# A change to a kernel

A Trainium2 kernel in raw Bass. Each change is traced through the code before it is run; then its result is given, and at the end why.

## The inputs

From the reference program:

~~~python
D_MODEL = 1024
BATCH = 1
SEQ = 256
DEPTH = 1
DEC_BATCH = 8
DEC_SEQ = 1
PAST_LEN = 2048
PAGE_SIZE = 128
N_HEADS = 8
HEAD_DIM = 64
ATTN_WIDTH = N_HEADS * HEAD_DIM
CONV_CH = D_MODEL // 2
CONV_WIDTH = 31
MOBA_BLOCK = 256
MOBA_TOPK = 3
Q_CHUNK = 16
D_FF = ((8 * D_MODEL // 3 + 255) // 256) * 256
EPS = 1e-6
NEG = -1e30
kernel_name = 'moba_conformer_hybrid_step'
_drawn_inputs = setup_inputs
def setup_inputs(seed: int = 0) -> dict:
    key = jax.random.key(seed)
    ks = jax.random.split(key, 24)
    f32 = jnp.float32
    n_pages = PAST_LEN // PAGE_SIZE
    n_used = DEC_BATCH * n_pages
    n_phys = n_used + max(1, n_used // 4)
    nrm = lambda k, shape, s: jax.random.normal(k, shape, f32) * s
    page_table = jax.random.permutation(ks[0], n_phys)[:n_used].reshape(DEC_BATCH, n_pages).astype(jnp.int32)
    w_in_cols = 3 * ATTN_WIDTH + 2 * CONV_CH + 2 * D_MODEL
    return {
        'x_prompt': nrm(ks[1], (BATCH, SEQ, D_MODEL), 1.0),
        'x_sample': nrm(ks[2], (DEC_BATCH, DEC_SEQ, D_MODEL), 1.0),
        'cache_k': nrm(ks[3], (n_phys, PAGE_SIZE, N_HEADS, HEAD_DIM), 1.0),
        'cache_v': nrm(ks[4], (n_phys, PAGE_SIZE, N_HEADS, HEAD_DIM), 1.0),
        'state_conv': nrm(ks[5], (DEC_BATCH, CONV_WIDTH - 1, CONV_CH), 0.5),
        'page_table': page_table,
        'c_prompt': nrm(ks[6], (BATCH, D_MODEL), 1.0),
        'c_sample': nrm(ks[7], (DEC_BATCH, D_MODEL), 1.0),
        'w_ada': nrm(ks[8], (D_MODEL, 6 * D_MODEL), 0.5 * D_MODEL ** -0.5),
        'b_ada': nrm(ks[9], (6 * D_MODEL,), 0.01),
        'g_norm1': 1.0 + nrm(ks[10], (D_MODEL,), 0.02),
        'w_in': nrm(ks[11], (D_MODEL, w_in_cols), D_MODEL ** -0.5),
        'g_q': 1.0 + nrm(ks[12], (HEAD_DIM,), 0.02),
        'g_k': 1.0 + nrm(ks[13], (HEAD_DIM,), 0.02),
        'w_attn_proj': nrm(ks[14], (ATTN_WIDTH, D_MODEL), ATTN_WIDTH ** -0.5),
        'w_dwconv': nrm(ks[15], (CONV_WIDTH, 1, CONV_CH), CONV_WIDTH ** -0.5),
        'b_dwconv': nrm(ks[16], (CONV_CH,), 0.01),
        'g_conv_ln': 1.0 + nrm(ks[17], (CONV_CH,), 0.02),
        'b_conv_ln': nrm(ks[18], (CONV_CH,), 0.01),
        'w_conv_proj': nrm(ks[19], (CONV_CH, D_MODEL), CONV_CH ** -0.5),
        'w_out': nrm(ks[20], (D_MODEL, D_MODEL), D_MODEL ** -0.5),
        'g_norm2': 1.0 + nrm(ks[21], (D_MODEL,), 0.02),
        'w_ffn_in': nrm(ks[22], (D_MODEL, 2 * D_FF), D_MODEL ** -0.5),
        'w_ffn_out': nrm(ks[23], (D_FF, D_MODEL), D_FF ** -0.5),
    }
def setup_inputs(seed=0):
    import zlib
    import numpy as np
    out = dict(_drawn_inputs(seed))
    spreads = {}
    factors = {'b_ada': 2.866,
     'g_norm1': 2.821,
     'g_q': 18.507,
     'g_k': 7.813,
     'b_dwconv': 8.0,
     'g_conv_ln': 23.495,
     'b_conv_ln': 48.583,
     'g_norm2': 8.0}
    for name, (base, spread) in spreads.items():
        noise = np.random.default_rng([zlib.crc32(name.encode()), seed]).standard_normal(out[name].shape)
        drawn = base * np.exp(spread * noise) if base else spread * noise
        out[name] = __import__('jax').numpy.asarray(drawn.astype(out[name].dtype))
    for name, factor in factors.items():
        out[name] = (out[name] * factor).astype(out[name].dtype)
    return out
~~~

## The kernel

This version passes the check below. Parts that the changes do not touch are left out, as marked.

~~~python
from contextlib import ExitStack
# ... lines 2 to 7 stand in the diff
AX = mybir.AxisListType
P = 128
D = 1024
KD = D // P
S = 256
B = 8
R = S + B
H, DH = 8, 64
A = H * DH
AT = A // P
C = 512
CT = C // P
TAPS = 31
DFF = 2816
FT = DFF // P
PG = 16
CH = 4
PC = PG // CH
NB = 8
TOPK = 3
PAST = PG * P
# ... lines 29 to 32 left out
SLOT = 4096
RING = 3
PAIRS = B // 2
V_ADA, V_G1, V_G2, V_BDW, V_GLN, V_BLN, V_GQ, V_GK, V_ROWS = 0, 48, 56, 64, 68, 72, 76, 77, 78
SLOTS = (["ada0", "ada1", "ada2", "ada3", "q", "k", "v", "glu"]
         + [f"{kind}{b}" for b in range(B) for kind in ("mix", "mod")]
         + ["conv", "attn", "out0", "out1"] + [f"fin{n}" for n in range(FT // 2)] + [f"fout{n}" for n in range(KD)])
FILLS = ([f"x{t}" for t in range(8)] + ["c", "ada0", "ss1", "ada1", "vec", "adt0", "ada2", "adt1", "ada3", "adt2", "adt3"]
         + [f"q{t}" for t in range(4)] + [f"sqq{t}" for t in range(4)]
         + ["k0", "k1", "k2", "qs", "k3"] + [f"sqk{t}" for t in range(4)]
         + [f"v{t}" for t in range(4)] + ["kn0", "kn1", "ks", "so", "vn0", "vn1", "vs", "a0", "b0"]
         + ["st0", "st1", "st2", "st3"])
for _b in range(B):
    FILLS += [f"g{2 * _b}", f"ada{4 + _b}", f"g{2 * _b + 1}"]
    if _b == B - 1:
        FILLS += ["ct", "lnm"]
    FILLS.append(f"adt{4 + _b}")
    if _b < B - 2:
        FILLS.append(f"{'ab'[_b % 2]}{_b // 2 + 1}")
FILLS += (["lnv"] + [f"cp{t}" for t in range(8)] + [f"ap{t}" for t in range(8)]
          + [f"o{t}" for t in range(8)] + [f"f{n}" for n in range(2 * FT)]
          + [f"y{t}" for t in range(5)] + ["y00", "y10", "y20"] + [f"y{t}" for t in range(5, 8)] + ["y01", "y11", "y21"])
NUMBER = {name: n for n, name in enumerate(FILLS)}
LAST_FILL = {"q": "q3", "k": "k3", "v": "v3", "glu": "b0", "conv": "cp7", "attn": "ap7", "out0": "o3", "out1": "o7"}
LAST_FILL.update({f"ada{n}": f"ada{n}" for n in range(4)})
for _b in range(B):
    LAST_FILL[f"mix{_b}"] = f"{'ab'[_b % 2]}{_b // 2 + 1}" if _b < B - 2 else f"g{2 * _b + 1}"
# ... lines 60 to 65 stand in the diff
            y_prompt, y_sample, k_prompt, v_prompt, conv_prompt, k_sample, v_sample, conv_sample):
# ... lines 67 to 89 stand in the diff
        ident = sb("ident", [P, P])
        ones = sb("ones", [P, P])
        halves = sb("halves", [P, P])
        distm = sb("distm", [P, 384])
        slopes = sb("slopes", [P, H])
        dists = sb("dists", [P, PG])
        alib = sb("alib", [P, PG, H])
        lower = sb("lower", [P, NB, NB])
        vt = sb("vt", [P, V_ROWS + TAPS * CT])
        vec = vt[:, 0:V_ROWS]
        taps = vt[:, V_ROWS:].rearrange("p (t c) -> p t c", c=CT)
        modT = sb("modT", [P, 48, B + 1])
        cT = sb("cT", [P, KD, 32])
        gs = sb("gs", [P, KD, B + 1])
        sall = sb("sall", [P, 2, PG, H])
        s1 = sb("s1", [P, PG + 1, H])
        sown = sb("sown", [P, B, H])
        ppad = sb("ppad", [P, PG, 32])
        pvm = sb("pvm", [P, A])
        headof = sb("headof", [P, H])
        mrow = sb("mrow", [P, 2, P])
        eps = sb("eps", [P, 1])
        diag = sb("diag", [H, PG, H])
        gate = sb("gate", [H, NB])
        cmp1 = sb("cmp1", [H, NB, NB])
        cmp2 = sb("cmp2", [H, NB, NB])
        pen = sb("pen", [H, NB, 2, H])
        tiny = sb("tiny", [P, 64])
        m1, nmx, dg, es, rinv, own = (tiny[:, 0:8], tiny[0:H, 8:9], tiny[0:H, 16:24], tiny[:, 24:32],
                                      tiny[:, 32:40], tiny[:, 40:44])
# ... lines 120 to 133 stand in the diff
        rstd = prT[:, 0:R]
        soq = gates[0:B, 6, 0:2 * B * H].rearrange("p (t n) -> p t n", t=2)
        roots = [gates[:, 12 + t, :] for t in range(4)]
        lnf = kring[:, 0, 0:R]
        lnsq = kring[:, 1:4, :].rearrange("p a n -> p (a n)")[:, 0:CT * R].rearrange("p (t r) -> p t r", r=R)
        tmp2 = cvT
        sq = gates[:, 0:8, :]
        acc = [pb("acc0"), pb("acc1")]
        qbc = [pb("qbc0"), pb("qbc1")]
        chain = pb("chain")
# ... lines 144 to 146 left out
        vec_in, x_in, c_in, st_in, pt_in = sem("vec_in"), sem("x_in"), sem("c_in"), sem("st_in"), sem("pt_in")
        w_full = [sem(f"w_full{n}") for n in range(RING)]
        k_full = [sem(f"k_full{n}") for n in range(CH)]
        v_full = [sem(f"v_full{n}") for n in range(CH)]
        k_used, v_used = sem("k_used"), sem("v_used")
        consts = sem("consts")
        pool_step = sem("pool_step")
        acc_full = sem("acc_full")
        acc_free = [sem("acc_free0"), sem("acc_free1")]
        act_step, dve_step = sem("act_step"), sem("dve_step")
        c_silu, x_sq, h_ready, x_gone = sem("c_silu"), sem("x_sq"), sem("h_ready"), sem("x_gone")
        sq_ready, q_ready, k_ready = sem("sq_ready"), sem("q_ready"), sem("k_ready")
        so_ready, u_ready, nat_ready = sem("so_ready"), sem("u_ready"), sem("nat_ready")
        qsel_ready, qbc_ready = sem("qsel_ready"), sem("qbc_ready")
        scored = sem("scored")
        gs_ready, pen_ready, mask_ready, bias_ready = sem("gs_ready"), sem("pen_ready"), sem("mask_ready"), sem("bias_ready")
        m1_ready, m1t_ready, dg_ready, mb_ready = sem("m1_ready"), sem("m1t_ready"), sem("dg_ready"), sem("mb_ready")
        s2_ready, e_ready, es_ready, tot_ready = sem("s2_ready"), sem("e_ready"), sem("es_ready"), sem("tot_ready")
        p_ready, pvm_ready, pv_ready, o_ready = sem("p_ready"), sem("pvm_ready"), sem("pv_ready"), sem("o_ready")
        st_ready = sem("st_ready")
        ps_ready, pb_ready, pe_ready, pn_ready = sem("ps_ready"), sem("pb_ready"), sem("pe_ready"), sem("pn_ready")
        pt_ready, pc_ready, po_ready, pp_ready = sem("pt_ready"), sem("pc_ready"), sem("po_ready"), sem("pp_ready")
# ... lines 169 to 174 stand in the diff
        def when_full(eng, name):
            eng.wait_ge(acc_full, NUMBER[name] + 1)
            return acc[NUMBER[name] % 2]
        def freed(ins, name):
# ... lines 179 to 184 stand in the diff
                eng.dma_start(ring[:, g, :], cache[bass.ds(page, 1)].rearrange("o p h d -> p (o h d)"))\
                    .then_inc(full[c], 16)
        @block.sync
        def _(sp):
            for t in range(2):
                sp.dma_start(xn[:, t, :], x_prompt[0, t * P:(t + 1) * P, :]).then_inc(x_in, 16)
            sp.dma_start(xn[0:B, 2, :], x_sample[:, 0, :]).then_inc(x_in, 16)
            sp.dma_start(pages[:, :], page_table.rearrange("(o b) p -> o (b p)", o=1)).then_inc(pt_in, 16)
            def load(name):
# ... lines 194 to 200 stand in the diff
                    return w[:, c0:c0 + n_].rearrange("(k p) n -> p k n", p=P)
                glu0 = 3 * A
                if kind == "ada":
                    parts = [(full, cols(w_ada, 512 * num, 512))]
                elif kind == "mod":
                    parts = [(full, cols(w_ada, 512 * (4 + num), 512))]
                elif kind in ("q", "k", "v"):
                    parts = [(full, cols(w_in, A * "qkv".index(kind), A))]
                elif kind == "glu":
                    parts = [(full[:, :, 0:P], cols(w_in, glu0, P)), (full[:, :, P:2 * P], cols(w_in, glu0 + C, P))]
                elif kind == "mix":
                    parts = [(full[:, :, 0:2 * P], cols(w_in, glu0 + 2 * C + 2 * P * num, 2 * P))]
                    if num < B - 2:
                        parts.append((full[:, :, 2 * P:3 * P], cols(w_in, glu0 + C * (num % 2) + P * (num // 2 + 1), P)))
                elif kind in ("conv", "attn"):
                    w = w_conv_proj if kind == "conv" else w_attn_proj
                    parts = [(dst.rearrange("p (k n) -> p k n", k=4), w.rearrange("(k p) n -> p k n", p=P))]
                elif kind == "out":
                    parts = [(full, cols(w_out, 512 * num, 512))]
                elif kind == "fin":
                    c0 = 256 * num
                    parts = [(full[:, :, 0:256], cols(w_ffn_in, c0, 256)),
                             (full[:, :, 256:512], cols(w_ffn_in, DFF + c0, 256))]
                else:
                    parts = [(dst[:, 0:FT * P].rearrange("p (k n) -> p k n", k=FT), cols(w_ffn_out, P * num, P))]
                if len(parts) == 1:
                    (d, s), half = parts[0], parts[0][0].shape[1] // 2
                    parts = [(d[:, 0:half, :], s[:, 0:half, :]), (d[:, half:, :], s[:, half:, :])]
                for d, s in parts:
                    sp.dma_start(d, s).then_inc(w_full[n % RING], 16)
            def load_k(b, c):
                if b >= 1:
                    sp.wait_ge(k_used, 2 * (CH * (b - 1) + c + 1))
                load_pages(sp, kring, cache_k, k_full, b, c)
# ... lines 235 to 239 left out
            sp.wait_ge(pt_in, 16)
# ... lines 241 to 268 left out
            for e in range(2):
                for t in range(3):
                    wait_freed(sp, f"y{t}{e}")
                    half = slice(512 * e, 512 * e + 512)
                    dst = y_prompt[0, t * P:(t + 1) * P, half] if t < 2 else y_sample[:, 0, half]
                    sp.dma_start(dst, yn[0:dst.shape[0], t, half]).then_inc(stored, 16)
            sp.wait_ge(stored, 16 * 15)
        @block.gpsimd
        def _(pool):
            steps = [0]
            def step(ins):
                steps[0] += 1
                ins.then_inc(pool_step, 1)
                pool.wait_ge(pool_step, steps[0])
            g = nc.gpsimd
            step(g.memset(ident[:, :], 0.0))
            g.affine_select(out=ident[:, :], in_=ident[:, :], compare_op=ALU.not_equal, fill=1.0,
                            base=0, pattern=[[-1, P]], channel_multiplier=1).then_inc(consts, 1)
# ... lines 287 to 308 left out
            step(g.affine_select(out=distm[:, 0:P], in_=distm[:, 0:P], compare_op=ALU.is_ge, fill=FAR,
                                 base=0, pattern=[[-1, P]], channel_multiplier=1))
            step(g.affine_select(out=distm[:, P:384], in_=distm[:, P:384], compare_op=ALU.is_ge, fill=FAR,
                                 base=P, pattern=[[-1, 2 * P]], channel_multiplier=1))
# ... lines 313 to 319 left out
            step(g.affine_select(out=lower[:, :, :], in_=lower[:, :, :], compare_op=ALU.is_gt, fill=0.0,
                                 base=0, pattern=[[1, NB], [-1, NB]], channel_multiplier=0))
# ... lines 322 to 327 left out
            g.memset(u[:, :, 0:TAPS - 1], 0.0).then_inc(consts, 1)
            pool.wait_ge(pt_in, 16)
            pool.wait_ge(acc_full, NUMBER["q3"] + 1)
            for b in range(B):
                for c in range(CH):
                    if b >= 1:
                        pool.wait_ge(v_used, CH * (b - 1) + c + 1)
                    load_pages(pool, vring, cache_v, v_full, b, c)
        @block.scalar
        def _(act):
            steps = [0]
            def step(ins):
                steps[0] += 1
                ins.then_inc(act_step, 1)
                act.wait_ge(act_step, steps[0])
            def func(out, in_, f, **kw):
                return nc.scalar.activation(out, in_, f, **kw)
# ... lines 345 to 347 left out
            func(cn, cn, ACT.Silu).then_inc(c_silu, 1)
# ... lines 349 to 358 left out
            act.dma_start(conv_sample[:, 0:TAPS - 2, :], state_conv[:, 1:TAPS - 1, :]).then_inc(stored, 16)
            for n in range(4):
# ... lines 361 to 365 left out
                if n >= 2:
                    act.wait_ge(acc_full, NUMBER[f"adt{n - 2}"] + 1)
                mod_rows(f"ada{n}", n % 2)
            def raw(name, t):
# ... lines 370 to 373 left out
                if name != "v":
                    wait_freed(act, f"{name}{t}")
                    if n_sq >= 4:
                        act.wait_ge(acc_full, NUMBER[f"sqq{n_sq - 4}"] + 1)
                    func(tmp2[:, n_sq % 4, :], dst, ACT.Square).then_inc(sq_ready, 1)
# ... lines 379 to 402 left out
            def glu(name, t):
                bank = when_full(act, f"{name}{t}")
                if name == "a":
                    freed(func(u[:, t, TAPS - 1:], bank[:, 0:R], ACT.Copy), f"a{t}")
                else:
                    freed(func(cvT[:, t, :], bank[:, 0:R], ACT.Sigmoid), f"b{t}")
# ... lines 409 to 412 left out
            for t in range(2):
                act.dma_start(v_prompt[0, t * P:(t + 1) * P].rearrange("p h d -> p (h d)"), vnat[:, t, :]).then_inc(stored, 16)
                act.dma_start(k_prompt[0, t * P:(t + 1) * P].rearrange("p h d -> p (h d)"), knat[:, t, :]).then_inc(stored, 16)
            act.dma_start(k_sample.rearrange("b o h d -> b (o h d)"), skv[:, 0, :]).then_inc(stored, 16)
            act.dma_start(v_sample.rearrange("b o h d -> b (o h d)"), skv[:, 1, :]).then_inc(stored, 16)
            def gate(n):
                bank = when_full(act, f"g{n}")
                freed(func(gates[:, n, :], bank[:, 0:R], ACT.Sigmoid), f"g{n}")
            for b in range(B):
                i, j = b // 2, b % 2
                act.wait_ge(pb_ready, b + 1)
                for t, (c0, c1) in enumerate(((0, P), (P, 384))):
                    func(pr[:, c0:c1], pr[:, c0:c1], ACT.Exp, bias=pmx[:, t:t + 1],
                         accum_out=psum_[:, t:t + 1]).then_inc(pe_ready, 1)
                act.wait_ge(pt_ready, b + 1)
                act.wait_ge(pp_ready, b)
                func(prT[:, :], psT[:, 0:384], ACT.Copy).then_inc(pc_ready, 1)
                act.wait_ge(s2_ready, b + 1)
                func(s1[:, :, :], s1[:, :, :], ACT.Exp).then_inc(e_ready, 1)
                gate(2 * b)
                mod_rows(f"ada{4 + b}", j)
                gate(2 * b + 1)
# ... lines 435 to 440 stand in the diff
                func(oT[DH * j:DH * j + DH, i, 0:S], psO[DH * j:DH * j + DH, 0:S], ACT.Copy).then_inc(po_ready, 1)
                if b < B - 2:
                    glu("ab"[j], i + 1)
            root("lnv", C, lnf)
            act.wait_ge(ln_s, 1)
# ... lines 446 to 463 stand in the diff
                    bank = when_full(act, f"y{t}{e}")
                    freed(func(yn[0:rows, t, 512 * e:512 * e + 512], bank[0:rows, :], ACT.Copy), f"y{t}{e}")
        @block.vector
        def _(dve):
            v = nc.vector
            steps = [0]
            def step(ins):
                steps[0] += 1
                ins.then_inc(dve_step, 1)
                dve.wait_ge(dve_step, steps[0])
            for t in range(KD):
                bank = when_full(dve, f"x{t}")
                freed(v.tensor_copy(xT[:, t, :], bank[:, 0:R]), f"x{t}")
            wait_freed(dve, "x7")
            wait_freed(dve, "x6")
            v.tensor_tensor(hT[:, :, :], xT[:, :, :], xT[:, :, :], ALU.mult).then_inc(x_sq, 1)
            def row_factors(name):
                wait_freed(dve, name)
                step(v.reciprocal(rstd, rstd))
            def modulation(n):
                bank = when_full(dve, f"adt{n}")
                ins = v.tensor_tensor(modT[:, 4 * n:4 * n + 4, :],
# ... lines 486 to 488 left out
                freed(ins, f"adt{n}")
            def norm_scale(g_row, scale):
                step(v.tensor_scalar(gs[:, :, :], modT[:, scale:scale + KD, :], 1.0, None, ALU.add))
                step(v.tensor_tensor(gs[:, :, :], gs[:, :, :],
                                     vec[:, g_row:g_row + KD].unsqueeze(2).to_broadcast([P, KD, B + 1]), ALU.mult))
            def norm(g_row, shift, scale, out_sem):
                norm_scale(g_row, scale)
                step(v.tensor_tensor(hT[:, :, S:R], hT[:, :, S:R], gs[:, :, 1:B + 1], ALU.mult))
                step(v.tensor_tensor(hT[:, :, S:R], hT[:, :, S:R], modT[:, shift:shift + KD, 1:B + 1], ALU.add))
                for t in range(KD):
                    v.tensor_scalar(hT[:, t, 0:S], hT[:, t, 0:S], gs[:, t, 0:1], modT[:, shift + t, 0:1],
# ... lines 500 to 520 left out
            def score(b, half):
                dve.wait_ge(k_full[half // 2], 16 * PC * (b + 1))
# ... lines 523 to 525 left out
                v.tensor_tensor(prod[:, :, :], kring[:, n * half:n * half + n, :],
                                qbc[b % 2][:, :].unsqueeze(1).to_broadcast([P, n, A]), ALU.mult).then_inc(k_used, 1)
                dve.wait_ge(k_used, 2 * CH * b + half + 1)
# ... lines 529 to 531 left out
                dve.wait_ge(scored, 2 * CH * b + half + 1)
# ... lines 533 to 547 left out
            def gated_glu(t):
                wait_freed(dve, f"a{t}")
                wait_freed(dve, f"b{t}")
                v.tensor_tensor(u[:, t, TAPS - 1:], u[:, t, TAPS - 1:], cvT[:, t, :], ALU.mult).then_inc(u_ready, 1)
# ... lines 552 to 580 left out
            for b in range(B):
# ... lines 582 to 645 left out
                v.tensor_reduce(es, s1[:, 0:PG, :].rearrange("p g h -> p h g"), AX.X, ALU.add).then_inc(es_ready, 1)
# ... lines 647 to 651 left out
                step(v.tensor_tensor(rinv, chain[:, 0:H], s1[:, PG, :], ALU.add))
                step(v.reciprocal(rinv, rinv))
                v.tensor_tensor(ppad[:, :, 0:H], s1[:, 0:PG, :], rinv.unsqueeze(1).to_broadcast([P, PG, H]),
                                ALU.mult).then_inc(p_ready, 1)
                step(v.tensor_tensor(s1[:, PG, :], s1[:, PG, :], rinv, ALU.mult))
                for e in range(2):
                    rows = slice(DH * e, DH * e + DH)
                    step(v.tensor_tensor(own[rows, :], s1[rows, PG, e:H:2], vT[rows, :, S + b], ALU.mult))
# ... lines 660 to 663 left out
                dve.wait_ge(v_used, CH * (b + 1))
                v.tensor_tensor(pvm[:, :].rearrange("p (h d) -> p h d", d=DH),
                                chain[:, :].rearrange("p (h d) -> p h d", d=DH),
# ... lines 667 to 670 left out
                if b == 0:
                    dve.wait_ge(stored, 16 * 7)
                for e in range(2):
                    rows = slice(DH * e, DH * e + DH)
                    v.tensor_tensor(oT[rows, :, S + b], own[rows, :], chain[rows, 0:AT], ALU.add).then_inc(o_ready, 1)
                dve.wait_ge(o_ready, 2 * b + 2)
                meanwhile(7)
                if b < B - 1:
                    modulation(4 + b)
                convolve(16 * j + 11, min(16 * j + 16, TAPS))
            norm_scale(V_G2, 32)
            wait_freed(dve, f"g{2 * B - 1}")
            wait_freed(dve, f"g{2 * B - 2}")
# ... lines 684 to 690 stand in the diff
                v.tensor_tensor(hT[:, t, :], hT[:, t, :], qkvT[:, 4 + t % 2, :], ALU.add).then_inc(mix_ready, 1)
            def gated_add(name, gt, t, out_sem):
                bank = when_full(dve, name)
                step(v.tensor_tensor(cvs[:, 0, :], bank[:, S:R], modT[:, gt + t, 1:B + 1], ALU.mult))
# ... lines 695 to 701 stand in the diff
                v.tensor_tensor(sq[:, t, :], xT[:, t, :], xT[:, t, :], ALU.mult).then_inc(x2_sq, 1)
            dve.wait_ge(root2_ready, 1)
            step(v.reciprocal(rstd, rstd))
            step(v.tensor_tensor(hT[:, :, S:R], xT[:, :, S:R], rstd[:, S:R].unsqueeze(1).to_broadcast([P, KD, B]),
                                 ALU.mult))
            step(v.tensor_tensor(hT[:, :, S:R], hT[:, :, S:R], gs[:, :, 1:B + 1], ALU.mult))
            step(v.tensor_tensor(hT[:, :, S:R], hT[:, :, S:R], modT[:, 24:24 + KD, 1:B + 1], ALU.add))
            for t in range(KD):
# ... lines 710 to 723 stand in the diff
            def bank_for(name):
                n = NUMBER[name]
                if n >= 2:
                    pe.wait_ge(acc_free[n % 2], n // 2)
                return acc[n % 2]
            def slot_ready(name, k=KD):
                n = SLOTS.index(name)
                pe.wait_ge(w_full[n % RING], 32 * (n // RING + 1))
                width = FT * P if k == FT else SLOT
                return wring[:, n % RING, 0:width].rearrange("p (k n) -> p k n", k=k)
            def product(bank, c0, width, w, tile, src, last_inc=None, cols=None):
                nk = w.shape[1]
                for k in range(nk):
                    ins = mm(bank[:, c0:c0 + width], w[:, k, P * tile:P * tile + P], src[:, k, :],
                             start=k == 0, stop=k == nk - 1)
                return ins
            pe.wait_ge(consts, 1)
            pe.wait_ge(x_in, 48)
            for t in range(KD):
                bank = bank_for(f"x{t}")
                for r in range(2):
                    nc.tensor.transpose(bank[:, P * r:P * r + P], xn[:, r, P * t:P * t + P], ident[:, :])
                nc.tensor.transpose(bank[:, S:R], xn[0:B, 2, P * t:P * t + P], ident[0:B, 0:B]).then_inc(acc_full, 1)
            pe.wait_ge(c_silu, 1)
            bank = bank_for("c")
            n9 = B + 1
            for t in range(KD):
                ins = nc.tensor.transpose(bank[:, n9 * t:n9 * t + n9], cn[:, P * t:P * t + P], ident[0:n9, 0:n9])
            ins.then_inc(acc_full, 1)
            def sums(name, src, nk, lhsT=ones):
                bank = bank_for(name)
                for k in range(nk):
                    ins = mm(bank[:, 0:R], lhsT[:, :], src[:, k, :], start=k == 0, stop=k == nk - 1)
                ins.then_inc(acc_full, 1)
            def modulation(n):
                w = slot_ready(f"ada{n}" if n < 4 else f"mod{n - 4}")
                bank = bank_for(f"ada{n}")
                for kk in range(KD):
                    for t in range(4):
                        ins = mm(bank[32 * t:32 * t + 32, 0:P], cT[:, kk, :], w[:, kk, P * t:P * t + P],
                                 start=kk == 0, stop=kk == KD - 1)
                ins.then_inc(acc_full, 1)
            def mod_turned(n):
                wait_freed(pe, f"ada{n}")
                bank = bank_for(f"adt{n}")
                nc.tensor.transpose(bank[:, 0:P], mrow[:, n % 2, :], ident[:, :]).then_inc(acc_full, 1)
# ... lines 770 to 778 left out
            nc.tensor.transpose(bank[:, V_ROWS:V_ROWS + TAPS * CT], tapn, ident[0:TAPS * CT, 0:TAPS * CT]).then_inc(acc_full, 1)
# ... lines 780 to 784 left out
            def tile(name, w, t, src, ready=None, k0=0, k1=KD):
                bank = bank_for(name) if k0 == 0 else acc[NUMBER[name] % 2]
                for k in range(k0, k1):
                    if ready is not None:
                        pe.wait_ge(ready, k + 1)
                    ins = mm(bank[:, 0:R], w[:, k, P * t:P * t + P], src[:, k, :], start=k == 0, stop=k == KD - 1)
                if k1 == KD:
                    ins.then_inc(acc_full, 1)
            def rows(slot, names, src, tiles=None, ready=None):
                w = slot_ready(slot)
                for t, name in zip(tiles or range(len(names)), names):
                    tile(name, w, t, src, ready if name == names[0] else None)
            def to_rows(name, src, c0, n):
                bank = bank_for(name)
                for t in range(4):
                    ins = nc.tensor.transpose(bank[0:n, P * t:P * t + P], src[:, t, c0:c0 + n], ident[:, :])
                ins.then_inc(acc_full, 1)
            def spread_query(b):
                if b >= 2:
                    pe.wait_ge(scored, 2 * CH * (b - 1))
                mm(qbc[b % 2][:, :], ident[0:B, b:b + 1].to_broadcast([B, P]), snat[:, :], start=True, stop=True)\
                    .then_inc(qbc_ready, 1)
            def prompt_scores(h):
# ... lines 808 to 810 left out
                mm(psS[:, P:384], qT[rws, t, P:S], kT[rws, t, 0:S], start=True, stop=True).then_inc(ps_ready, 1)
# ... lines 812 to 834 left out
            mm(bank[:, 0:B * H], ones[0:B, :], soq[:, 1, :], start=True, stop=True).then_inc(acc_full, 1)
# ... lines 836 to 844 left out
            for t in range(CT):
                bank = bank_for(f"st{t}")
                for r in range(2):
                    ins = nc.tensor.transpose(bank[:, 120 * r:120 * r + 120], stn[:, r, P * t:P * t + P], ident[0:120, 0:120])
                ins.then_inc(acc_full, 1)
            prompt_scores(0)
            for b in range(B):
                i, j = b // 2, b % 2
                pe.wait_ge(scored, 2 * CH * (b + 1))
# ... lines 854 to 861 left out
                nc.tensor.transpose(chain[0:H, 0:P], m1, ident[:, :]).then_inc(m1t_ready, 1)
# ... lines 863 to 865 left out
                mm(chain[:, 0:H], ones[0:H, :], dg, start=True, stop=True).then_inc(mb_ready, 1)
                pe.wait_ge(pn_ready, b + 1)
                pe.wait_ge(pc_ready, b)
                for t in range(3):
                    ins = nc.tensor.transpose(psT[:, P * t:P * t + P], pr[:, P * t:P * t + P], ident[:, :])
                ins.then_inc(pt_ready, 1)
# ... lines 872 to 877 left out
                mm(psO[rws, P:S], vnat[:, 1, vcols], prT[:, S:384], start=False, stop=True).then_inc(pp_ready, 1)
# ... lines 879 to 884 left out
                mm(chain[:, 0:H], ones[:, :], es, start=True, stop=True).then_inc(tot_ready, 1)
                if b < B - 1:
                    tile(f"g{2 * b + 1}", mix, 1, hT, k1=5)
                else:
                    mod_turned(4 + b)
                    pe.wait_ge(ln_c, 2)
                    sums("lnv", lnsq, CT)
                pe.wait_ge(p_ready, b + 1)
                for c in range(CH):
                    pe.wait_ge(v_full[c], 16 * PC * (b + 1))
                    for q in range(PC):
                        ins = mm(chain[32 * q:32 * q + 32, :], ppad[:, PC * c + q, :], vring[:, PC * c + q, :],
                                 start=c == 0, stop=c == CH - 1)
                    ins.then_inc(v_used, 1)
                if b < B - 1:
                    tile(f"g{2 * b + 1}", mix, 1, hT, k0=5)
                    mod_turned(4 + b)
                pe.wait_ge(pvm_ready, b + 1)
                for t in range(AT):
                    ins = mm(chain[:, t:t + 1], pvm[:, P * t:P * t + P], ones[:, 0:1], start=True, stop=True)
                ins.then_inc(pv_ready, 1)
                if b + 2 < B:
                    tile(f"{'ab'[j]}{i + 1}", mix, 2, hT)
# ... lines 908 to 911 left out
            def square_sum(t):
                pe.wait_ge(x2_sq, t + 1)
                ins = mm(chain[:, 0:R], ones[:, :], sq[:, t, :], start=t == 0, stop=t == KD - 1)
                if t == KD - 1:
                    ins.then_inc(ss2_ready, 1)
            for slot, name, src in (("conv", "cp", cvT), ("attn", "ap", oT)):
                w = slot_ready(slot, 4)
                if name == "cp":
                    pe.wait_ge(cv_ready, CT)
                else:
                    pe.wait_ge(o_ready, 2 * B)
# ... lines 923 to 942 stand in the diff
INS = ["x_prompt", "x_sample", "cache_k", "cache_v", "state_conv", "page_table", "c_prompt", "c_sample",
       "w_ada", "b_ada", "g_norm1", "w_in", "g_q", "g_k", "w_attn_proj", "w_dwconv", "b_dwconv",
       "g_conv_ln", "b_conv_ln", "w_conv_proj", "w_out", "g_norm2", "w_ffn_in", "w_ffn_out"]
OUTS = [("y_prompt", (1, S, D)), ("y_sample", (B, 1, D)), ("k_prompt", (1, S, H, DH)), ("v_prompt", (1, S, H, DH)),
        ("conv_prompt", (1, TAPS - 1, C)), ("k_sample", (B, 1, H, DH)), ("v_sample", (B, 1, H, DH)),
        ("conv_sample", (B, TAPS - 1, C))]
def kernel(**inputs):
    import numpy as np
    import concourse.bacc as bacc
# ... lines 952 to 954 left out
    for name in INS:
        a = np.ascontiguousarray(inputs[name])
        arrays[f"in_{name}"] = a
        args[name] = nc.dram_tensor(f"in_{name}", a.shape, mybir.dt.from_np(a.dtype), kind="ExternalInput").ap()
    for name, shape in OUTS:
        args[name] = nc.dram_tensor(f"out_{name}", shape, F32, kind="ExternalOutput").ap()
    program(nc, **args)
    r = run_bass_kernel_spmd(nc, [arrays], core_ids=[0])
    return tuple(r.results[0][f"out_{name}"] for name, _ in OUTS)
~~~

## The check

Each version is built for the chip and then run in the instruction-level simulator with its race detector on. The run must end, and the outputs must be finite and agree with the reference within bounds. A version can fail by a data race, a semaphore race, a deadlock, NaN or inf, wrong values, a read of memory that it has not written, or a refusal by the build. The simulator fills memory that was never written with NaN and refuses most reads of bytes that still belong to an earlier tile. The race detector takes semaphore waits and drains, with what follows from them, as order. Queue order serves between TensorE's matmuls and transposes, except in the row-tile case below; on another engine it does not order a compute instruction's write after an earlier compute instruction's read, whatever the distance. It also counts as data races, when nothing orders them, two engines on one PSUM bank and 32-partition quadrant, reads included; two matmuls from different row tiles of one tiling mode into one bank and quadrant; and two Pool instructions in which different Q7 cores both read or both write the same 16 partitions, the cores being counted from each operand's start partition. A wait on an engine's compute instruction covers its earlier compute instructions. Most reads of SBUF or PSUM bytes last written under another tensor's name are refused, padding included.

## Change 1, to the kernel above

~~~diff
--- before.py
+++ after.py
@@ -2,6 +2,7 @@
 import concourse.bass as bass
 from concourse import mybir
 F32 = mybir.dt.float32
+F32R = mybir.dt.float32r
 I32 = mybir.dt.int32
 ALU = mybir.AluOpType
 ACT = mybir.ActivationFunctionType
@@ -60,6 +61,12 @@
     LAST_FILL[f"mod{_b}"] = f"ada{4 + _b}"
 LAST_FILL.update({f"fin{n}": f"f{4 * n + 3}" for n in range(FT // 2)})
 LAST_FILL.update({f"fout{n}": f"y{n}" for n in range(KD)})
+UNITS = ([(f"o{t}", f"out{t // 4}", t % 4, 0, KD) for t in range(8)]
+         + [(f"f{4 * n + e}", f"fin{n}", (0, 2, 1, 3)[e], 0, KD) for n in range(FT // 2) for e in range(4)]
+         + [(f"y{t}", f"fout{t}", 0, k, min(k + 8, FT)) for t in range(KD) for k in range(0, FT, 8)])
+UNIT_RING = 4
+AHEAD = UNIT_RING - 1
+LAST_UNIT = {slot: u for u, (_, slot, _, _, _) in enumerate(UNITS)}
 def program(nc, x_prompt, x_sample, cache_k, cache_v, state_conv, page_table, c_prompt, c_sample,
             w_ada, b_ada, g_norm1, w_in, g_q, g_k, w_attn_proj, w_dwconv, b_dwconv,
             g_conv_ln, b_conv_ln, w_conv_proj, w_out, g_norm2, w_ffn_in, w_ffn_out,
@@ -67,23 +74,16 @@
     with ExitStack() as ctx:
         def sb(name, shape, dt=F32):
             return ctx.enter_context(nc.sbuf_tensor(name, shape, dt))
+        def sb_early(name, shape, dt=F32):
+            return early.enter_context(nc.sbuf_tensor(name, shape, dt))
         def pb(name):
             return ctx.enter_context(nc.psum_tensor(name, [P, 512], F32))
         def sem(name):
             return ctx.enter_context(nc.semaphore(name))
         wring = sb("wring", [P, RING, SLOT])
-        kring = sb("kring", [P, PG, A])
-        vring = sb("vring", [P, PG, A])
-        prod = sb("prod", [P, PC // 2, A])
         xT = sb("xT", [P, KD, R])
         hT = sb("hT", [P, KD, R])
-        qkvT = sb("qkvT", [P, 12, R])
-        qT, kT, vT = qkvT[:, 0:4, :], qkvT[:, 4:8, :], qkvT[:, 8:12, :]
-        vnat = sb("vnat", [P, 2, A])
-        u = sb("u", [P, CT, TAPS - 1 + R])
         cvT = sb("cvT", [P, CT, R])
-        gates = sb("gates", [P, 16, R])
-        oT = sb("oT", [P, AT, R])
         pr = sb("pr", [P, 384])
         prT = sb("prT", [P, 384])
         snat = sb("snat", [B, A])
@@ -120,14 +120,30 @@
         pmx, psum_, prin = tiny[:, 48:50], tiny[:, 50:52], tiny[:, 52:54]
         cvs = sb("cvs", [P, CT, B])
         pages = sb("pages", [1, B * PG], I32)
+        early = ExitStack()
+        vring = sb_early("vring", [P, PG, A])
+        kring = sb_early("kring", [P, PG, A])
+        prod = sb_early("prod", [P, PC // 2, A])
+        qkvT = sb_early("qkvT", [P, 12, R])
+        vnat = sb_early("vnat", [P, 2, A])
+        u = sb_early("u", [P, CT, TAPS - 1 + R])
+        gates = sb_early("gates", [P, 16, R])
+        oT = sb_early("oT", [P, AT, R])
+        early.close()
+        whi = sb("whi", [P, UNIT_RING, 8, P], F32R)
+        wlo = sb("wlo", [P, UNIT_RING, 8, P], F32R)
+        xhi = sb("xhi", [P, KD, R], F32R)
+        xlo = sb("xlo", [P, KD, R], F32R)
+        fhi = sb("fhi", [P, FT, R], F32R)
+        flo = sb("flo", [P, FT, R], F32R)
+        yn = sb("yn", [P, 3, D])
+        qT, kT, vT = qkvT[:, 0:4, :], qkvT[:, 4:8, :], qkvT[:, 8:12, :]
         xn = vring[:, 0:6, :].rearrange("p (t k) n -> p t (k n)", t=3)
         cn = vring[0:B + 1, 6:8, :].rearrange("p k n -> p (k n)")
         stn = gates[0:120, 8:12, :].rearrange("p t r -> p (t r)")[:, 0:2 * C].rearrange("p (t n) -> p t n", t=2)
         vecn = vring[0:V_ROWS, 10, 0:P]
         tapn = vring[0:TAPS * CT, 10, P:2 * P]
         ownp = cvT[0:B, 0:2, :].rearrange("p t r -> p (t r)")[:, 0:A]
-        fT = kring[:, 0:12, :].rearrange("p a n -> p (a n)")[:, 0:FT * R].rearrange("p (t r) -> p t r", r=R)
-        yn = vring[:, 0:6, :].rearrange("p (t k) n -> p t (k n)", t=3)
         knat = oT[:, :, :].rearrange("p t r -> p (t r)")[:, 0:2 * A].rearrange("p (t n) -> p t n", t=2)
         ctn = prod[0:TAPS - 1 + B, 0, :]
         skv = gates[0:B, 2:6, :].rearrange("p t r -> p (t r)")[:, 0:2 * A].rearrange("p (t n) -> p t n", t=2)
@@ -169,6 +185,8 @@
         ln_c, ln_s, cv_ready = sem("ln_c"), sem("ln_s"), sem("cv_ready")
         mix_ready, x2_ready, x2_sq, h2_ready = sem("mix_ready"), sem("x2_ready"), sem("x2_sq"), sem("h2_ready")
         ss2_ready, root2_ready = sem("ss2_ready"), sem("root2_ready")
+        whi_ready, wlo_ready, part_used = sem("whi_ready"), sem("wlo_ready"), sem("part_used")
+        xhi_ready, xlo_ready = sem("xhi_ready"), sem("xlo_ready")
         silu_ready, f_ready, y_ready = sem("silu_ready"), sem("f_ready"), sem("y_ready")
         stored = sem("stored")
         block = ctx.enter_context(nc.Block())
@@ -179,6 +197,20 @@
             return ins.then_inc(acc_free[NUMBER[name] % 2], 1)
         def wait_freed(eng, name):
             eng.wait_ge(acc_free[NUMBER[name] % 2], NUMBER[name] // 2 + 1)
+        def unit(u):
+            _, slot, t, k0, k1 = UNITS[u]
+            n, kn = SLOTS.index(slot), FT if slot[:4] == "fout" else KD
+            width = FT * P if kn == FT else SLOT
+            w = wring[:, n % RING, 0:width].rearrange("p (k n) -> p k n", k=kn)[:, k0:k1, P * t:P * t + P]
+            return w, u % UNIT_RING, k1 - k0, (w_full[n % RING], 32 * (n // RING + 1))
+        def unit_place_free(eng, u):
+            if u >= UNIT_RING:
+                name, _, _, _, k1 = UNITS[u - UNIT_RING]
+                if name[0] == "y" and k1 < FT:
+                    parts = sum(1 for x in UNITS[:u - UNIT_RING + 1] if x[0][0] == "y" and x[4] < FT)
+                    eng.wait_ge(part_used, parts)
+                else:
+                    eng.wait_ge(acc_full, NUMBER[name] + 1)
         def load_pages(eng, ring, cache, full, b, c):
             for g in range(PC * c, PC * c + PC):
                 page = eng.value_load(pages[0:1, bass.ds(PG * b + g, 1)], min_val=0, max_val=NPHYS - 1)
@@ -194,7 +226,11 @@
                 n = SLOTS.index(name)
                 dst = wring[:, n % RING, :]
                 if n >= RING:
-                    sp.wait_ge(acc_full, NUMBER[LAST_FILL[SLOTS[n - RING]]] + 1)
+                    before = SLOTS[n - RING]
+                    if before in LAST_UNIT:
+                        sp.wait_ge(wlo_ready, LAST_UNIT[before] + 1)
+                    else:
+                        sp.wait_ge(acc_full, NUMBER[LAST_FILL[before]] + 1)
                 full = dst.rearrange("p (k n) -> p k n", k=KD)
                 kind, num = name.rstrip("0123456789"), int(name[len(name.rstrip("0123456789")):] or 0)
                 def cols(w, c0, n_):
@@ -435,6 +471,9 @@
                 if b == B - 1:
                     bank = when_full(act, "ct")
                     freed(func(ctn[:, :], bank[0:TAPS - 1 + B, :], ACT.Copy), "ct")
+                    wait_freed(act, "ct")
+                    act.dma_start(conv_prompt[0], ctn[0:TAPS - 1, :]).then_inc(stored, 16)
+                    act.dma_start(conv_sample[:, TAPS - 2, :], ctn[TAPS - 1:, :]).then_inc(stored, 16)
                 if b == 0:
                     act.wait_ge(stored, 16 * 7)
                 act.wait_ge(pp_ready, b + 1)
@@ -446,18 +485,34 @@
             for t in range(CT):
                 func(cvT[:, t, :], cvT[:, t, :], ACT.Silu, scale=vec[:, V_GLN + t:V_GLN + t + 1],
                      bias=vec[:, V_BLN + t:V_BLN + t + 1]).then_inc(cv_ready, 1)
-            func(es[:, 0:1], eps[:, :], ACT.Sqrt)
-            act.wait_ge(ss2_ready, 1)
-            func(rstd, chain[:, 0:R], ACT.Sqrt, scale=1.0 / D, bias=eps[:, :]).then_inc(root2_ready, 1)
-            for n in range(FT):
-                bank = when_full(act, f"f{2 * n}")
-                if n >= 2:
-                    wait_freed(act, f"f{2 * n - 3}")
-                freed(func(tmp2[:, n % 2, :], bank[:, 0:R], ACT.Silu), f"f{2 * n}")
-            wait_freed(act, "ct")
-            act.dma_start(conv_prompt[0], ctn[0:TAPS - 1, :]).then_inc(stored, 16)
-            act.dma_start(conv_sample[:, TAPS - 2, :], ctn[TAPS - 1:, :]).then_inc(stored, 16)
-            act.wait_ge(stored, 16 * 9)
+            def split_weights(u):
+                if u < len(UNITS):
+                    w, place, n, full = unit(u)
+                    act.wait_ge(*full)
+                    unit_place_free(act, u)
+                    func(whi[:, place, 0:n, :], w, ACT.Copy).then_inc(whi_ready, 1)
+            def split_rows(ready):
+                for t in range(KD):
+                    act.wait_ge(ready, t + 1)
+                    func(xhi[:, t, :], hT[:, t, :], ACT.Copy).then_inc(xhi_ready, 1)
+            act.wait_ge(v_used, CH * B)
+            for u_ in range(AHEAD):
+                split_weights(u_)
+            split_rows(mix_ready)
+            for u_ in range(len(UNITS)):
+                split_weights(u_ + AHEAD)
+                name = UNITS[u_][0]
+                if name == f"o{KD - 1}":
+                    func(es[:, 0:1], eps[:, :], ACT.Sqrt)
+                    act.wait_ge(ss2_ready, 1)
+                    func(rstd, chain[:, 0:R], ACT.Sqrt, scale=1.0 / D, bias=eps[:, :]).then_inc(root2_ready, 1)
+                    split_rows(h2_ready)
+                if name[0] == "f" and int(name[1:]) % 2 == 0:
+                    n = int(name[1:]) // 2
+                    bank = when_full(act, name)
+                    if n >= 2:
+                        wait_freed(act, f"f{2 * n - 3}")
+                    freed(func(tmp2[:, n % 2, :], bank[:, 0:R], ACT.Silu), name)
             for e in range(2):
                 for t in range(3):
                     rows = P if t < 2 else B
@@ -684,7 +739,21 @@
             for t in range(8):
                 bank = when_full(dve, f"cp{t}")
                 freed(v.tensor_tensor(hT[:, t, :], bank[:, 0:R], gates[:, 8 + t, :], ALU.mult), f"cp{t}")
+            def split_weights(u):
+                if u < len(UNITS):
+                    w, place, n, _ = unit(u)
+                    dve.wait_ge(whi_ready, u + 1)
+                    v.tensor_tensor(wlo[:, place, 0:n, :], w, whi[:, place, 0:n, :].bitcast(F32), ALU.subtract)\
+                        .then_inc(wlo_ready, 1)
+            def split_row(t, base):
+                dve.wait_ge(xhi_ready, base + t + 1)
+                v.tensor_tensor(xlo[:, t, :], hT[:, t, :], xhi[:, t, :].bitcast(F32), ALU.subtract)\
+                    .then_inc(xlo_ready, 1)
+            for u_ in range(AHEAD):
+                split_weights(u_)
             for t in range(8):
+                if t >= 1:
+                    split_row(t - 1, 0)
                 bank = when_full(dve, f"ap{t}")
                 freed(v.tensor_tensor(qkvT[:, 4 + t % 2, :], bank[:, 0:R], gates[:, t, :], ALU.mult), f"ap{t}")
                 wait_freed(dve, f"ap{t}")
@@ -695,7 +764,9 @@
                 freed(v.scalar_tensor_tensor(xT[:, t, 0:S], bank[:, 0:S], modT[:, gt + t, 0:1], xT[:, t, 0:S],
                                              ALU.mult, ALU.add), name)
                 v.tensor_tensor(xT[:, t, S:R], xT[:, t, S:R], cvs[:, 0, :], ALU.add).then_inc(out_sem, 1)
+            split_row(KD - 1, 0)
             for t in range(8):
+                split_weights(t + AHEAD)
                 gated_add(f"o{t}", 16, t, x2_ready)
                 dve.wait_ge(x2_ready, t + 1)
                 wait_freed(dve, f"o{t}")
@@ -710,14 +781,28 @@
                 step(v.tensor_tensor(hT[:, t, 0:S], xT[:, t, 0:S], rstd[:, 0:S], ALU.mult))
                 v.tensor_scalar(hT[:, t, 0:S], hT[:, t, 0:S], gs[:, t, 0:1], modT[:, 24 + t, 0:1],
                                 ALU.mult, ALU.add).then_inc(h2_ready, 1)
-            for n in range(FT):
-                bank = when_full(dve, f"f{2 * n + 1}")
-                wait_freed(dve, f"f{2 * n}")
-                freed(v.tensor_tensor(fT[:, n, :], bank[:, 0:R], tmp2[:, n % 2, :], ALU.mult), f"f{2 * n + 1}")
-                wait_freed(dve, f"f{2 * n + 1}")
-            for t in range(8):
-                gated_add(f"y{t}", 40, t, y_ready)
-                dve.wait_ge(y_ready, t + 1)
+                if t >= 1:
+                    split_row(t - 1, KD)
+            split_row(KD - 1, KD)
+            dve.wait_ge(xlo_ready, 2 * KD)
+            dve.wait_ge(stored, 16 * 9)
+            for u_ in range(8, len(UNITS)):
+                split_weights(u_ + AHEAD)
+                name, _, _, _, k1 = UNITS[u_]
+                if name[0] == "f" and int(name[1:]) % 2 == 1:
+                    n = int(name[1:]) // 2
+                    bank = when_full(dve, name)
+                    wait_freed(dve, f"f{2 * n}")
+                    freed(v.tensor_tensor(hT[:, n % 2, :], bank[:, 0:R], tmp2[:, n % 2, :], ALU.mult), name)
+                    wait_freed(dve, name)
+                    step(v.tensor_copy(fhi[:, n, :], hT[:, n % 2, :]))
+                    v.tensor_tensor(flo[:, n, :], hT[:, n % 2, :], fhi[:, n, :].bitcast(F32), ALU.subtract)\
+                        .then_inc(f_ready, 1)
+                    dve.wait_ge(f_ready, n + 1)
+                if name[0] == "y" and k1 == FT:
+                    t = int(name[1:])
+                    gated_add(name, 40, t, y_ready)
+                    dve.wait_ge(y_ready, t + 1)
         @block.tensor
         def _(pe):
             mm = nc.tensor.matmul
@@ -923,20 +1008,30 @@
                     pe.wait_ge(po_ready, B)
                 for t in range(8):
                     product(bank_for(f"{name}{t}"), 0, R, w, t, src).then_inc(acc_full, 1)
-            for t in range(KD):
-                tile(f"o{t}", slot_ready("out0" if t < 4 else "out1"), t % 4, hT, ready=mix_ready if t == 0 else None)
-                if t >= 1:
-                    square_sum(t - 1)
+            def split_unit(u, hi, lo, ready=None):
+                name, _, _, k0, k1 = UNITS[u]
+                place, nk = u % UNIT_RING, FT if name[0] == "y" else KD
+                pe.wait_ge(wlo_ready, u + 1)
+                bank = bank_for(name) if k0 == 0 else acc[NUMBER[name] % 2]
+                for k in range(k0, k1):
+                    if ready is not None:
+                        pe.wait_ge(ready[0], ready[1] + k + 1)
+                    mm(bank[:, 0:R], whi[:, place, k - k0, :], lo[:, k, :], start=k == 0, stop=False)
+                    mm(bank[:, 0:R], wlo[:, place, k - k0, :], hi[:, k, :], start=False, stop=False)
+                    ins = mm(bank[:, 0:R], whi[:, place, k - k0, :], hi[:, k, :], start=False, stop=k == nk - 1)
+                ins.then_inc(acc_full if k1 == nk else part_used, 1)
+            for u_ in range(KD):
+                split_unit(u_, xhi, xlo, (xlo_ready, 0) if u_ == 0 else None)
+                if u_ >= 1:
+                    square_sum(u_ - 1)
             square_sum(KD - 1)
-            for n in range(FT // 2):
-                rows(f"fin{n}", [f"f{4 * n + e}" for e in range(4)], hT, tiles=(0, 2, 1, 3),
-                     ready=h2_ready if n == 0 else None)
-            wait_freed(pe, f"f{2 * FT - 1}")
-            for t in range(KD):
-                w = slot_ready(f"fout{t}", FT)
-                product(bank_for(f"y{t}"), 0, R, w, 0, fT).then_inc(acc_full, 1)
-                if t in (4, KD - 1):
-                    e = t // 5
+            for u_ in range(KD, KD + 2 * FT):
+                split_unit(u_, xhi, xlo, (xlo_ready, KD) if u_ == KD else None)
+            for u_ in range(KD + 2 * FT, len(UNITS)):
+                name, _, _, _, k1 = UNITS[u_]
+                split_unit(u_, fhi, flo, (f_ready, 0) if name == "y0" else None)
+                if k1 == FT and name in ("y4", "y7"):
+                    e = int(name[1:]) // 5
                     pe.wait_ge(y_ready, 4 * e + 4)
                     for r in range(3):
                         to_rows(f"y{r}{e}", xT[:, 4 * e:4 * e + 4, :], P * r, P if r < 2 else B)
~~~

### Trace

1. Hunks in diff order.
- Adds `F32R`.
- Adds `UNITS` (8 o units, 44 f, 24 y: 76 in all), `UNIT_RING` 4, `AHEAD` 3 and `LAST_UNIT`.
- Moves vring, kring, prod, qkvT, vnat, u, gates and oT into an `early` stack that is closed. whi, wlo, xhi, xlo, fhi, flo and yn are allocated after it; fT disappears.
- Adds semaphores whi_ready, wlo_ready, part_used, xhi_ready and xlo_ready.
- Adds `unit` and `unit_place_free`.
- The SP refill wait becomes wlo_ready for split slots.
- The ACT ctn stores move earlier.
- The ACT tail becomes split_weights, split_rows and a loop over all units.
- DVE gets wlo/xlo/fhi/flo splits and a unit loop.
- PE gets split_unit, three matmuls per k, and y tiles in three parts.

2. Does the space fit? Early bytes per partition: 32768 + 32768 + 4096 + 12672 + 4096 + 4704 + 16896 + 4224 = 112224. Late bytes: 16384 + 16384 + 8448 + 8448 + 23232 + 23232 + 12288 = 108416. The late set is smaller, and those early tensors were all present before, so the peak does not rise.

3. Which old bytes does each late tensor cover, if the stack hands back the same addresses? whi and wlo cover vring exactly. xhi and xlo cover kring 0 to 16896. fhi covers the rest of kring, prod and 3264 bytes of qkvT. flo covers the rest of qkvT, vnat, u and gates up to byte 5024. yn covers the rest of gates and the first 416 bytes of oT.

4. whi over vring: ACT runs `act.wait_ge(v_used, CH * B)`, 32, reached by the last matmul reading vring. DVE writes wlo after `whi_ready`, so it follows too. Both close.

5. xhi over lnf and lnsq: ACT writes xhi[t] after `mix_ready`, a DVE instruction later than DVE's LN work, and PE's lnsq reads finished before fill lnv. For xlo, DVE waits on k_used and later on xhi_ready. No open read is visible.

6. fhi over ctn in prod: the stores of ctn bring stored to 9 × 16, and DVE has `dve.wait_ge(stored, 16 * 9)` before the f loop. The y stores cannot count early, since they need the y fills. flo over gates: sq is the view gates 0:8, read by PE in square_sum. DVE waits `root2_ready`, which follows `ss2_ready`, before any flo write. qkvT tiles 4 and 5 are read by the add that raises mix_ready, and xhi_ready follows that. Closed.

7. Reuse of hT. The norm rewrites hT after root2_ready. ACT's reads are covered by xhi_ready 8, and DVE's own xlo reads by PE's wait on xlo_ready before ss2. In the f loop, hT[:, n % 2] is written after xlo_ready 16, and the next reuse follows `f_ready` n+1. The second xhi pass follows ss2_ready, later than PE's o units. Closed.

8. Are the operands legal? Hi and lo parts are written as F32R by ACT and DVE, and both matmul operands are F32R. One matmul output is 264 fp32, 1056 bytes, inside a 2 KiB bank. The first of each chain has start at k == 0, and parts 2 and 3 of a y tile reuse the same bank with start False. hi·lo + lo·hi + hi·hi drops only lo·lo, so values should hold. The Trainium skill does not say how F32R rounds, but the split works either way.

9. Early unit trips. ACT and DVE prepare units 0, 1, 2. At t, DVE takes unit t+3, which needs PE unit t−1; PE unit t−1 needs bank o(t−3) freed, already done. At t=7, unit 10 needs o6. ACT then waits ss2_ready; square_sum(7) needs x2_sq 8 from DVE, whose splits are supplied. This progresses.

10. Middle trips. At u_=8 ACT prepares unit 11 (needs o7) and takes f0. At u_=9 it prepares 12 (needs f0, unit 8). At u_=10 it prepares 13 (needs f1, unit 9) and takes f2. DVE at u_=9 frees f1, which lets PE run f3. At u_=12 ACT waits for f1 freed: done. Weight slots: fin1 waits wlo_ready 4 (out0's last unit is 3), fin3 waits wlo_ready 12. Unit 12 is fin1's first. Progress holds.

11. Last stretch. y0 is units 52–54, y3 61–63, y4 64–66, y5 67–69, y6 70–72, y7 73–75. After unit 66 PE runs `pe.wait_ge(y_ready, 4 * e + 4)` with e=0, then to_rows for y00, y10, y20. Fill order is y3, y4, y00, y10, y20, y5. By `pe.wait_ge(acc_free[n % 2], n // 2)`, y00 needs y3 freed, y10 needs y4 freed, and y20 needs y00 freed. Does DVE reach y4? It is at u_=66 after splitting unit 69, whose place was unit 65. That completes, so y3 and y4 are freed.

12. Who frees y00? Only ACT: `freed(func(yn[0:rows, t, ...], bank[0:rows, :], ACT.Copy), f"y{t}{e}")`, placed after the whole `for u_ in range(len(UNITS))` loop. Can ACT leave the loop first? At u_=67 it splits unit 70, waiting on unit 66 (y4's acc_full): met. At u_=68 it splits unit 71, and `unit_place_free(act, 71)` looks at UNITS[67], y5 with k1=8. That is a part, so ACT waits part_used for the parts up to unit 67: y0 to y4 give 10, plus y5's first gives 11.

13. The eleventh part_used comes from PE unit 67, issued after to_rows y20. PE is held before y20's transposes, waiting for y00's free. PE waits for ACT's copy of y00, and ACT waits for PE's unit 67. Before the change ACT went straight from the f fills to the y copies, so this cycle is new. DVE then stops at u_=68 on whi_ready 72. No other printed line raises acc_free for y00 or part_used.

14. Weighing. The address overlays, the hT reuse and the early unit ring close on their waits. The PE–ACT cycle at y20 and unit 71 depends on program order alone, so every schedule meets it. F32R acceptance by the build is a smaller, uncertain risk. The forecast is a hang near the end of the output projection.

Verdict before the run: it deadlocks (chance of passing: 3 in 100).

### Result

The version deadlocked.

~~~text
DeadlockException: Deadlock detected!
simulate(): machine quiescent with 19 timeline(s) still parked — deadlock:
  Core 0: ACT waits for PE, PE waits for ACT.
  Core 0: ACT is stuck at I-4517 (Activation, kernel.py:380): part_used 
~~~

## Trying a fix

Steps 12 and 13 found this cycle. The message shows ACT stuck at I-4517 on part_used, cut off before its count, with ACT and PE waiting for each other. A repair must copy y00, y10 and y20 on ACT before unit 71's split, at y4's last unit.

~~~diff
--- before.py
+++ after.py
@@ -500,4 +500,9 @@
                 split_weights(u_)
             split_rows(mix_ready)
+            def copy_rows(e):
+                for t in range(3):
+                    nrows = P if t < 2 else B
+                    bank = when_full(act, f"y{t}{e}")
+                    freed(func(yn[0:nrows, t, 512 * e:512 * e + 512], bank[0:nrows, :], ACT.Copy), f"y{t}{e}")
             for u_ in range(len(UNITS)):
                 split_weights(u_ + AHEAD)
@@ -514,9 +519,7 @@
                         wait_freed(act, f"f{2 * n - 3}")
                     freed(func(tmp2[:, n % 2, :], bank[:, 0:R], ACT.Silu), name)
-            for e in range(2):
-                for t in range(3):
-                    rows = P if t < 2 else B
-                    bank = when_full(act, f"y{t}{e}")
-                    freed(func(yn[0:rows, t, 512 * e:512 * e + 512], bank[0:rows, :], ACT.Copy), f"y{t}{e}")
+                if name == "y4" and UNITS[u_][4] == FT:
+                    copy_rows(0)
+            copy_rows(1)
         @block.vector
         def _(dve):
~~~

At u_=66 ACT has already split unit 69, so DVE can free y4 and PE can fill y00 and y10. ACT's copies then release y20, and PE goes on to units 67 to 69. The second half stays after the loop, when all splits are done. The earlier write of yn follows y00's fill, hence the gates and oT readers. A race or a value error that the hang hid remains the main risk, and a smaller one than success. Chance of passing: 85 in 100.

The patched version passed the check.

The run confirms that the deadlock is gone and shows no second fault behind it; the patched version was not run on a chip. The patch cures the fault. The split of unit 70 now comes after three copies. The try's "must copy y00, y10 and y20" is false for y20: unit 67 needs the banks of y00 and y10 only. Copying after unit 70's split would also do.

## Why change 1 failed

Both waits follow from program order, so the rule that decides the case comes from the code: an engine may not wait for work that its partner issues only after a release which the engine itself makes later. The old ACT tail had no look-ahead wait on a later PE unit before its y copies, and that protected them.

A chip would hang as well (not run); the Trainium skill's page on debugging hangs lists unsatisfiable semaphore waits as a cause of kernel hangs.

The trace in hindsight. The forecast was right, by the real cause. Steps 11 to 13 decided it; unit 71, UNITS[67], the count of 11 parts and y20's need of y00 all recompute. Step 13 has a false clause: "Before the change ACT went straight from the f fills to the y copies". The old code had `wait_freed(act, "ct")`, two DMA issues and `act.wait_ge(stored, 16 * 9)` between them; none of these waited for a later PE unit, so the cycle is still new. Step 14 places the hang "near the end of the output projection". The hang is in the product with `w_ffn_out`, after five of its eight tiles, and not in the one with `w_out`. The space sums of step 2 and the overlay offsets of step 3 recompute. The pass of the patched version settles, for this checker, step 14's doubt about F32R and the overlays in steps 4 to 6. Step 5 rested partly on left-out lines of the LN work and on `k_used`.

To carry over. When an engine that only drained banks at the end is also made to prepare operands ahead in a ring, check that no look-ahead wait standing before a drain needs work that the consumer issues only after that drain. Where one does, the drain must come before that wait; a drain that no such work depends on may stay behind it.
